# A change to a kernel

A Trainium2 kernel in raw Bass. Each change is traced through the code before it is run; then its result is given, and at the end why.

## The inputs

From the reference program:

~~~python
D_MODEL = 2048
BATCH = 1
SEQ = 256
DEPTH = 1
DEC_BATCH = 8
DEC_SEQ = 8
PAST_LEN = 256
PAGE_SIZE = 128
GLA_HEADS = 4
GLA_DK = 128
GLA_DV = 256
GLA_GATE_RANK = 16
GLA_TAU = 16.0
GLA_CHUNK = 64
GLA_WIDTH = GLA_HEADS * GLA_DV
NSA_HEADS = 16
NSA_KV = 4
NSA_GROUP = NSA_HEADS // NSA_KV
NSA_HD = 64
NSA_WIDTH = NSA_HEADS * NSA_HD
CMP_LEN = 32
CMP_STRIDE = 16
CMP_HIDDEN = 2 * NSA_HD
SEL_LEN = 64
SEL_TOPN = 16
WINDOW = 512
Q_BLOCK = 128
ROPE_THETA = 10000.0
MIX_WIDTH = GLA_WIDTH + NSA_WIDTH
D_FF = 5632
LN_EPS = 1e-5
ALPHA = (2.0 * DEPTH) ** 0.25
BETA = (8.0 * DEPTH) ** -0.25
NEG = -1e30
SPLIT_SIZES = (GLA_HEADS * GLA_DK, GLA_HEADS * GLA_DK, GLA_WIDTH, GLA_GATE_RANK, GLA_WIDTH,
               NSA_WIDTH, NSA_KV * NSA_HD, NSA_KV * NSA_HD, NSA_KV * NSA_HD, NSA_KV * NSA_HD,
               NSA_KV * NSA_HD, NSA_KV * NSA_HD, NSA_HEADS * 3)
IN_WIDTH = sum(SPLIT_SIZES)
SPLIT_POINTS = tuple(int(p) for p in np.cumsum(SPLIT_SIZES)[:-1])
~~~

The reference program's inputs, by name, type and shape:

~~~text
x_prompt: float32 [1, 256, 2048]
x_sample: float32 [8, 8, 2048]
cache_cmp_kv: float32 [1, 20, 128, 2, 4, 64]
cache_slc_kv: float32 [1, 20, 128, 2, 4, 64]
cache_win_kv: float32 [1, 8, 256, 2, 4, 64]
state_gla: float32 [1, 8, 4, 128, 256]
page_table: int32 [8, 2]
w_ffn1_in: float32 [1, 2048, 11264]
w_ffn1_out: float32 [1, 5632, 2048]
w_in: float32 [1, 2048, 5696]
w_gla_gate2: float32 [1, 16, 512]
b_gla_gate2: float32 [1, 512]
gla_norm_g: float32 [1, 256]
cmp_pos: float32 [1, 2, 32, 64]
cmp_w1: float32 [1, 2, 2048, 128]
cmp_w2: float32 [1, 2, 128, 64]
w_out: float32 [1, 2048, 2048]
w_ffn2_in: float32 [1, 2048, 11264]
w_ffn2_out: float32 [1, 5632, 2048]
ln_g: float32 [1, 3, 2048]
ln_b: float32 [1, 3, 2048]
~~~

## The kernel

This version passes the check below. Parts that the changes do not touch are left out, as marked.

~~~python
from contextlib import ExitStack
import numpy as np
import concourse.bass as bass
from concourse import mybir
from concourse.alu_op_type import AluOpType as ALU
ACT = mybir.ActivationFunctionType
F32 = mybir.dt.float32
F32R = mybir.dt.float32r
U8 = mybir.dt.uint8
I32 = mybir.dt.int32
AX = mybir.AxisListType
P = 128
D = 2048
KD = D // P
TP, NB, TS = 256, 8, 8
T = TP + NB * TS
PAST, PAGE = 256, 128
NPG = PAST // PAGE
# ... lines 19 to 22 left out
GH, DV = 4, 256
NH, KV, G, HD = 16, 4, 4, 64
CL, CS = 32, 16
NC = (TP - CL) // CS + 1
# ... lines 27 to 31 left out
EPS = 1e-5
# ... lines 33 to 37 left out
T_GQ, T_GK, T_GV, T_GR, T_NQ, T_KV, NT = 0, 4, 8, 16, 24, 32, 44
T_OG = 0
K_ID, K_MEAN, K_RMS, K_ROT, K_COS, K_SIN = 0, 128, 256, 384, 512, 832
# ... lines 41 to 92 left out
def build(nc, A, O):
    ctx = ExitStack()
    with ctx:
        L = Layer()
        L.nc, L.A, L.O, L.ctx = nc, A, O, ctx
        L.scope = ctx
        def sem(name):
            return ctx.enter_context(nc.semaphore(name))
        def sb(name, shape, dt=F32, scope=None):
            return (scope or ctx).enter_context(nc.sbuf_tensor(name, shape, dt))
        L.sem, L.sb = sem, sb
        L.bank = [ctx.enter_context(nc.psum_tensor(f"bank{i}", [P, 512], F32)) for i in range(8)]
        L.cst = sb("cst", [P, K_ALL])
        L.lvl = sb("lvl", [P, LEVELS, T], U8)
        L.ln_gb = sb("ln_gb", [P, 2, 3, KD])
        L.xT = sb("xT", [P, KD, T])
        L.raw = [sb(f"raw{a}", [P, KD * P]) for a in range(2)]
        L.proj = sb("proj", [P, NT, T])
        L.gate = sb("gate", [P, T])
        L.hid = [sb(f"cmp_hid{n}", [P, NB + 1, KV, NC]) for n in range(2)]
        L.cmp_bias = sb("cmp_bias", [P, 2])
        L.table = sb("table", [1, NB * NPG], I32)
        L.loaded = [sem(f"loaded{a}") for a in range(2)]
        L.mixw_loaded = [sem(f"mixw_loaded{a}") for a in range(2)]
        L.hi = [sem(f"hi{a}") for a in range(2)]
        L.split = [sem(f"split{a}") for a in range(2)]
        L.multiplied = [sem(f"multiplied{a}") for a in range(2)]
        L.taken = [sem(f"taken{a}") for a in range(2)]
        L.added = [sem(f"added{a}") for a in range(2)]
        L.hidden_made = sem("hidden_made")
        L.cst_loaded = sem("cst_loaded")
        L.stored = sem("stored")
        L.sum_added = sem("sum_added")
        L.total = L.proj[:, 12]
        L.ln = {x: sem("ln_" + x) for x in ("mean", "centred", "squared", "summed", "root", "scaled",
                                            "shifted", "hi", "lo", "kept")}
        L.sums = 0
        L.n_stored = 0
        L.q = 0
        L.q_own = 0
        L.y = 0
        L.h = 0
# ... lines 135 to 137 left out
        projection(L, LayerNorm(L, 0), blocks)
        L.operands.close()
# ... lines 140 to 157 stand in the diff
        L.operands.close()
        write_outputs(L, LayerNorm(L, 2))
def open_operands(L, when):
    L.operands = ExitStack()
    L.xh = L.sb("xh_" + when, [P, KD, T], F32R, L.operands)
    L.xl = L.sb("xl_" + when, [P, KD, T], F32R, L.operands)
    L.wh = [L.sb(f"wh{a}_{when}", [P, KD * P], F32R, L.operands) for a in range(2)]
    L.wl = [L.sb(f"wl{a}_{when}", [P, KD * P], F32R, L.operands) for a in range(2)]
class LoadInputs:
    def __init__(self, L):
        self.L = L
# ... lines 169 to 174 left out
        self.turned, self.hi_made, self.bank_free, self.vectors_turned = (
            L.sem("x_" + x) for x in ("turned", "hi_made", "bank_free", "vectors_turned"))
    def sync(self, sp):
        L, A = self.L, self.L.A
# ... lines 179 to 186 left out
        L = self.L
        ident = L.cst[:, K_ID:K_ID + P]
# ... lines 189 to 201 left out
        L = self.L
# ... lines 203 to 214 left out
        L = self.L
# ... lines 216 to 228 left out
def multiply_unit(L, pe, q, a, nk, moving, first_wait=None):
# ... lines 230 to 258 left out
        self.L = L
        flat = L.proj[:].rearrange("p k t -> p (k t)")
        self.R = flat[:, 5120:9216].rearrange("p (b k m) -> p b k m", b=NB, k=KV)
        self.w1 = flat[:, 9216:11264].rearrange("p (l m) -> p l m", m=P)
        self.rows = [flat[:, 11264 + 512 * i:11776 + 512 * i].rearrange("p (k a d) -> p k a d", k=KV, a=2)
                     for i in range(4)]
        self.pos = flat[0:32, 13312:13440]
        self.posT = flat[:, 13440:13472]
        self.rows_in = [L.sem(f"blocks_rows_in{i}") for i in range(4)]
        self.w_in, self.table_in, self.pos_in = (L.sem("blocks_" + x) for x in ("w_in", "table_in", "pos_in"))
        self.turned, self.taken, self.hidden, self.acted, self.pos_turned, self.pos_taken = (
            L.sem("blocks_" + x) for x in ("turned", "taken", "hidden", "acted", "pos_turned", "pos_taken"))
        self.biased, self.bias_taken = L.sem("blocks_biased"), L.sem("blocks_bias_taken")
    def load_w1(self, sp, n):
        L = self.L
# ... lines 274 to 277 left out
        L = self.L
# ... lines 279 to 300 left out
        L = self.L
        ident = L.cst[:, K_ID:K_ID + P]
# ... lines 303 to 316 left out
        L, LT = self.L, CL // 2
# ... lines 318 to 333 left out
        L = self.L
# ... lines 335 to 346 left out
        L = self.L
# ... lines 348 to 353 left out
def ffn(L, name, w_in, w_out, before, side=None):
# ... lines 355 to 359 left out
    scope = ExitStack()
# ... lines 361 to 363 left out
        gate, up, hid = (L.proj[:, i] for i in range(3))
# ... lines 365 to 387 left out
            def _(dve):
                before.vector(dve, lambda a: split_unit(L, dve, q0, a, L.loaded, 16, own0, KD))
                for c in range(CH):
                    with dve.Fori(0 if c else 1, FC) as f:
                        split_pair(L, dve, f + (c * per + q0), L.loaded, 16, f + (c * per + own0), KD)
                    with dve.Fori(0, KD // 2) as n:
                        split_pair(L, dve, n + (c * per + (FC + q0)), L.loaded, 16,
                                   n + (c * per + (FC + own0)), FC)
# ... lines 396 to 499 left out
        self.L, self.n, self.last = L, n, n == 2
        self.t0 = n * KD
        self.sq, self.z, self.work = L.proj[:, 0:4], L.proj[:, 4:8], L.proj[:, 8:11]
# ... lines 503 to 510 left out
        L, ln, t0, ones = self.L, self.L.ln, self.t0, self.L.cst[:, K_MEAN:K_MEAN + P]
# ... lines 512 to 517 left out
        L, ln, t0, n, xT, z = self.L, self.L.ln, self.t0, self.n, self.L.xT, self.z
# ... lines 519 to 538 left out
        L, ln, t0, n, xT = self.L, self.L.ln, self.t0, self.n, self.L.xT
# ... lines 540 to 581 left out
    scope = ExitStack()
    with scope:
        w_small = L.sb("w_small", [P, KD, 80], scope=scope)
        cleared = L.sem("w_small_cleared")
# ... lines 586 to 609 left out
            def _(dve):
                dve.memset(w_small[:], 0.0).then_inc(cleared, 1)
                before.vector(dve, lambda a: split_unit(L, dve, q0, a, L.loaded, 16, own0, KD))
                with dve.Fori(1, 12) as i:
                    split_pair(L, dve, i + q0, L.loaded, 16, i + own0, KD)
                with dve.Fori(0, 4) as i:
                    split_pair(L, dve, i + (q0 + 12), q_loaded, 32, i, KD)
                with dve.Fori(0, 6) as i:
                    split_pair(L, dve, i + (q0 + 16), L.loaded, 16, i + (own0 + 12), KD)
# ... lines 619 to 634 left out
            def _(act):
                before.scalar(act)
                blocks.scalar_hidden(act, 1)
                with act.Fori(0, NP) as i:
                    for a in range(2):
                        act.wait_ge(L.multiplied[a], i + (q0 + 2))
                        act.activation(L.proj[:, bass.ds(i * 2 + a, 1), :],
                                       L.bank[a][:, 0:T].rearrange("p (o t) -> p o t", o=1),
                                       ACT.Copy).then_inc(L.taken[a], 1)
                act.wait_ge(small_mult, 1)
                act.activation(L.gate[64:80], L.bank[2][64:80, 0:T], ACT.Copy, scale=1.0 / ALPHA)
                act.activation(L.gate[0:48], L.bank[2][0:48, 0:T], ACT.Sigmoid, scale=1.0 / ALPHA
                               ).then_inc(small_taken, 1)
            @block.gpsimd
            def _(pool):
                before.gpsimd(pool)
    L.q += NP
    L.q_own += NP - 4
def turn_projection(L):
    nc, A, O, bank, proj = L.nc, L.A, L.O, L.bank, L.proj
    roped = [T_NQ + i for i in range(8)] + [T_KV + i for i in (0, 1, 4, 5, 8, 9)]
    NR = len(roped)
# ... lines 657 to 663 stand in the diff
        xc = L.sb("rope_xc", [P, 2, T], scope=scope)
        xs = L.sb("rope_xs", [P, 2, T], scope=scope)
        with nc.Block() as block:
# ... lines 667 to 690 left out
            def _(act):
                for i, (what, t, n) in enumerate(jobs):
                    act.wait_ge(turned, i + 1)
                    rows = P if t < 2 else T - TP
                    b = bank[2 + i % 4]
                    if what == "g":
                        act.activation(L.gate_tok[0:rows, t], b[0:rows, 0:48], ACT.Copy).then_inc(turned_out, 1)
                    else:
                        to = L.v_gla if what == "v" else L.kv_tok
                        act.activation(to[0:rows, t, n * 512:(n + 1) * 512], b[0:rows, :], ACT.Copy
                                       ).then_inc(turned_out, 1)
            @block.gpsimd
            def _(pool):
                for i, t in enumerate(roped):
                    if i >= 2:
                        pool.wait_ge(rope_done, i - 1)
                    pool.tensor_tensor(xc[:, i % 2], proj[:, t], L.cst[:, K_COS:K_COS + T], ALU.mult
                                       ).then_inc(by_cos, 1)
            @block.vector
            def _(dve):
                for i, t in enumerate(roped):
                    dve.wait_ge(rotated, i + 1)
                    dve.tensor_tensor(xs[:, i % 2], bank[i % 2][:, 0:T], L.cst[:, K_SIN:K_SIN + T],
                                      ALU.mult).then_inc(by_sin, 1)
                    dve.wait_ge(by_sin, i + 1)
                    dve.wait_ge(by_cos, i + 1)
                    dve.tensor_tensor(proj[:, t], xc[:, i % 2], xs[:, i % 2], ALU.add
# ... lines 718 to 723 stand in the diff
                L.n_stored += 1
                for t in range(3):
                    for n, what in enumerate(("cmp", "slc", "win")):
                        sp.wait_ge(turned_out, 6 + 3 * t + n + 1)
                        if t < 2:
                            dst = O[what + "_p"][0, 0, t * P:(t + 1) * P].rearrange("r s k d -> r (s k d)")
                            src = L.kv_tok[:, t, n * 512:(n + 1) * 512]
                            sp.dma_start(dst, src).then_inc(L.kv_stored, 16)
                        elif what != "win":
                            dst = O[what + "_s"][0].rearrange("b t s k d -> (b t) (s k d)")
                            sp.dma_start(dst, L.kv_tok[0:64, 2, n * 512:(n + 1) * 512]
                                         ).then_inc(L.kv_stored, 16)
                        else:
                            for b in range(NB):
                                dst = O["win_s"][0, b, PAST - TS:PAST].rearrange("t s k d -> t (s k d)")
# ... lines 739 to 741 left out
class Chain:
    def __init__(self, eng, sem):
        self.eng, self.sem, self.n = eng, sem, 0
    def __call__(self, ins):
        self.n += 1
        ins.then_inc(self.sem, 1)
    def settle(self):
        self.eng.wait_ge(self.sem, self.n)
def gla(L, s):
    nc, A, O, bank, proj = L.nc, L.A, L.O, L.bank, L.proj
    TT = GH * T
    NS = NB * TS
    gw2 = L.sb("gw2", [P, GH * P], scope=s)
    gb2 = L.sb("gb2", [P, GH], scope=s)
    norm_g = L.sb("norm_g", [P, 2], scope=s)
# ... lines 757 to 760 left out
    sq = L.sb("gla_sq", [P, 2 * GH, T], scope=s)
    QL = [L.sb("q_level", [P, GH, T], scope=s), sq[:, 0:GH]]
    KL = [L.sb("k_level", [P, GH, T], scope=s), sq[:, GH:2 * GH]]
    att = L.sb("gla_att", [P, GH, T], scope=s)
    attx = L.sb("gla_attx", [P, GH, P], scope=s)
# ... lines 766 to 775 stand in the diff
            sp.dma_start(gw2[64:80], A["w_gla_gate2"][0]).then_inc(w_loaded, 16)
            with nc.allow_non_contiguous_dma(reason="small vectors, feature-major"):
                sp.dma_start(gb2[:], A["b_gla_gate2"][0].rearrange("(h p) -> p h", p=P)).then_inc(w_loaded, 16)
                sp.dma_start(norm_g[:], A["gla_norm_g"][0].rearrange("(h p) -> p h", p=P)).then_inc(w_loaded, 16)
        @block.tensor
        def _(pe):
            pe.wait_ge(w_loaded, 48)
# ... lines 783 to 788 stand in the diff
            for h in range(GH):
                act.wait_ge(logit, h + 1)
                act.activation(B[:, h], bank[h][:, 0:T], ACT.Identity, bias=gb2[:, h:h + 1]).then_inc(biased, 1)
            act.wait_ge(biased, GH)
            act.activation(E[:], B[:], ACT.Abs).then_inc(act_s, 1)
            act.wait_ge(act_s, 1)
# ... lines 795 to 800 stand in the diff
            dve.wait_ge(act_s, 1)
# ... lines 802 to 806 left out
            dve.tensor_scalar(E[:], B[:], 1.0 / 16.0, None, ALU.mult).then_inc(dve_s, 1)
            dve.wait_ge(dve_s, 3)
            for h in range(GH):
                dve.tensor_tensor_scan(B[:, h], L.cst[:, K_RESET:K_RESET + T], E[:, h], 0.0,
                                       ALU.mult, ALU.add).then_inc(dve_s, 1)
            dve.tensor_scalar(proj[:, T_GQ:T_GQ + GH], proj[:, T_GQ:T_GQ + GH], P ** -0.5, None, ALU.mult
                              ).then_inc(dve_s, 1)
    diff, made_abs, made_e, made_q, made_k, scored, merged = (
        L.sem("gla_lv_" + x) for x in ("diff", "abs", "e", "q", "k", "scored", "merged"))
    turned, k_tok_made, o_ready, o_taken, eb_made, q_in = (
        L.sem("gla_o_" + x) for x in ("turned", "k_tok", "ready", "taken", "eb", "q_in"))
    k_made, st_mult, st_made, sp_ready, sp_taken, joined, squared, ms_ready = (
        L.sem("gla_s_" + x) for x in ("k", "mult", "made", "p_ready", "p_taken", "joined", "squared", "ms"))
    st_in = [L.sem(f"state_in{i}") for i in range(2)]
    st_out = [L.sem(f"state_out{i}") for i in range(2)]
    s0 = [L.raw[0][:, i * 1024:(i + 1) * 1024].rearrange("p (h v) -> p h v", h=GH) for i in range(2)]
    s_new = [L.raw[1][:, i * 1024:(i + 1) * 1024].rearrange("p (h v) -> p h v", h=GH) for i in range(2)]
    k_one = [L.sb(f"k_one{i}", [NS, GH * P], scope=s) for i in range(2)]
    EB = L.sb("decay_samples", [P, GH, NS], scope=s)
    QS = L.sb("q_samples", [P, GH, NS], scope=s)
# ... lines 827 to 832 stand in the diff
        @block.vector
        def _(dve):
# ... lines 835 to 885 left out
            for lv in range(1, LEVELS + 1):
# ... lines 887 to 889 left out
                if lv >= 2:
                    dve.wait_ge(scored, GH * (lv - 1))
                dve.tensor_tensor(QL[lv % 2][:], q, E_[lv % 2][:], ALU.mult).then_inc(made_q, 1)
# ... lines 893 to 898 left out
            for n in range(2 * GH):
                dve.wait_ge(o_taken, n + 1)
# ... lines 901 to 906 stand in the diff
                if b >= 2:
                    act.wait_ge(st_mult, GH * (b - 1))
                act.activation(k_one[b % 2][:], k_tok[0:NS, 2], ACT.Copy,
                               scale=L.cst[0:NS, K_SEQ + b:K_SEQ + b + 1]).then_inc(k_made, 1)
            act.activation(EB[:], B[:, :, TP:T], ACT.Exp).then_inc(eb_made, 1)
            for n in range(LEVELS + 1):
# ... lines 913 to 920 left out
                if n == 1:
                    for t in range(3):
                        rows = P if t < 2 else NS
# ... lines 924 to 930 left out
            for n in range(2 * GH):
                act.wait_ge(o_ready, n + 1)
                act.activation(og[:, n], bank[n % 4][:, 0:T], ACT.Copy).then_inc(o_taken, 1)
            for h in range(GH):
                act.wait_ge(joined, 2 * h + 2)
                act.activation(sq[:, 2 * h:2 * h + 2], og[:, 2 * h:2 * h + 2], ACT.Square).then_inc(squared, 1)
            for i in range(2):
# ... lines 938 to 943 stand in the diff
                pool.wait_ge(made_e, n + 1)
                if n == 2:
                    pool.wait_ge(turned, 3)
# ... lines 947 to 952 stand in the diff
                if b >= 2:
                    sp.wait_ge(st_made, GH * (b - 1))
                sp.dma_start(s0[b % 2], A["state_gla"][0, b].rearrange("h k v -> k h v")
# ... lines 956 to 970 left out
        def _(pe):
# ... lines 972 to 1034 left out
            for h in range(GH):
                for t in range(2):
                    mm = pe.matmul(bank[5 + h // 2][:, (h % 2) * DV:(h % 2 + 1) * DV],
                                   k_tok[:, t, h * P:(h + 1) * P], L.v_gla[:, t, h * DV:(h + 1) * DV],
                                   start=(t == 0), stop=(t == 1))
                if h % 2:
                    mm.then_inc(sp_ready, 1)
            pe.wait_ge(o_taken, 2 * GH)
            for h in range(GH):
                pe.wait_ge(squared, h + 1)
                for c in range(2):
# ... lines 1046 to 1168 stand in the diff
    ident = L.cst[:, K_ID:K_ID + P]
# ... lines 1170 to 1173 left out
    PR = [L.sb(f"probs{i}", [P, 2, GW], scope=s) for i in range(RING)]
# ... lines 1175 to 1180 stand in the diff
    table = L.table
    q_s = proj[:, T_KV:T_KV + 4].rearrange("p k t -> p (k t)")[:, 0:2 * NB * 2 * G * TS].rearrange(
        "p (h b a c) -> p h b a c", h=2, b=NB, a=2)
    items = [(p, a, g, qt) for qt in range(2) for p in range(2) for g in range(G) for a in range(2)]
    NP_, NI = len(items), len(items) + NB
# ... lines 1186 to 1193 left out
    scored, masked, maxed, exped, summed, weighed, turned, taken, out_ready, out_taken, filled = (
# ... lines 1195 to 1198 left out
    with nc.Block() as block:
        @block.sync
        def _(sp):
            def load(b, kv, buffer, landed):
                for g in range(NPG):
                    page = sp.value_load(table[0:1, b * NPG + g:b * NPG + g + 1], min_val=0,
                                         max_val=A["cache_slc_kv"].shape[1] - 1)
                    slc = A["cache_slc_kv"][0, bass.ds(page, 1), :, kv].rearrange("o r k d -> (o r) (k d)")
# ... lines 1207 to 1213 stand in the diff
                    load(b, 0, past_k[b % 2], k_in[b % 2])
                if b >= 1:
                    v = b - 1
                    if v >= 5:
                        sp.wait_ge(out_ready, NP_ + v - 4)
                    load(v, 1, past_v[v % 5], v_in[v % 5])
        @block.tensor
        def _(pe):
            def scores(i):
                if i >= 2:
                    pe.wait_ge(masked, 2 * (i - 1))
                main, small = bank[i % 2], bank[2 + i % 2]
                if i < NP_:
                    p, a, g, qt = items[i]
                    w = width(i)
                    r = slice(a * HD, (a + 1) * HD)
                    qT = proj[r, T_NQ + 4 * p + g, qt * P:(qt + 1) * P]
# ... lines 1231 to 1237 stand in the diff
                pe.wait_ge(filled, 6)
                c = TP + b * TS
                for p in range(2):
                    o = slice(64 * p, 64 * p + 64)
                    qT = q_s[:, p, b].rearrange("p a c -> p (a c)")
                    for n in range(2):
# ... lines 1244 to 1250 stand in the diff
                    pe.wait_ge(taken, 2 * turn_no[x])
                if x < 0:
                    b = -1 - x
                    pe.wait_ge(k_in[b % 2], 64 * (b // 2 + 1))
                    for n in range(2):
                        for p in range(2):
                            for g in range(NPG):
                                mm = pe.transpose(bank[4 + n][:, p * PAST + g * P:p * PAST + (g + 1) * P],
                                                  past_k[b % 2][:, n, g, p * P:(p + 1) * P], ident)
                    mm.then_inc(turned, 1)
# ... lines 1261 to 1272 left out
            def outputs(i):
# ... lines 1274 to 1276 left out
                pt = PT[i % 2]
                o_bank = bank[6 + i % 2]
                if i < NP_:
                    p, a, g, qt = items[i]
                    kv = 2 * p + a
                    o = o_bank[a * HD:(a + 1) * HD, 0:P]
                    chunks = width(i) // P
                    for n in range(2):
                        for c in range(chunks):
# ... lines 1286 to 1296 stand in the diff
                        for c in range(2):
# ... lines 1298 to 1306 stand in the diff
                if i < NI:
                    scores(i)
# ... lines 1309 to 1313 left out
        def _(dve):
            def weigh(i):
# ... lines 1316 to 1319 left out
                dve.reciprocal(st[:, 4], st[:, 3]).then_inc(summed, 1)
                dve.wait_ge(summed, 3 * i + 2)
                if i < NP_:
                    p, a, g, qt = items[i]
# ... lines 1324 to 1330 stand in the diff
                dve.tensor_scalar(w[:, 0, 0:wd], w[:, 0, 0:wd], st[:, 3, 1:2], None, ALU.mult)
                dve.tensor_scalar(w[:, 1, 0:wd], w[:, 1, 0:wd], st[:, 3, 2:3], None, ALU.mult)
                dve.tensor_scalar(wc[:], wc[:], st[:, 3, 0:1], None, ALU.mult).then_inc(weighed, 1)
            def take_scores(i):
                sc, scc, st = S[i % 2], S_cmp[i % 2], stat[i % RING]
                main, small = bank[i % 2], bank[2 + i % 2]
                dve.wait_ge(scored, i + 1)
# ... lines 1338 to 1347 left out
                else:
                    new = L.cst[:, K_NEW:K_NEW + 32].rearrange("p (n k) -> p n k", n=2)
                    dve.tensor_copy(sc[:, :, 0:PAST], main[:].rearrange("p (n k) -> p n k", n=2))
                    dve.tensor_tensor(sc[:, :, PAST:GW], small[:, 0:32].rearrange("p (n k) -> p n k", n=2), new,
                                      ALU.add).then_inc(masked, 1)
                    dve.tensor_tensor(scc[:], small[:, 32:48], L.cst[:, K_NEW + 32:K_NEW + 48], ALU.add
# ... lines 1354 to 1356 left out
                dve.tensor_reduce(st[:, 0, 0:1], scc[:], AX.X, ALU.max).then_inc(maxed, 1)
# ... lines 1358 to 1363 stand in the diff
                    weigh(0)
            dve.memset(q_s, 0.0).then_inc(filled, 1)
            dve.wait_ge(filled, 1)
            for p in range(2):
                for a in range(2):
                    r = slice(a * HD, (a + 1) * HD)
                    for g in range(G):
                        last = dve.tensor_copy(
                            q_s[r, p, :, a, g * TS:(g + 1) * TS],
                            proj[r, T_NQ + 4 * p + g, TP:T].rearrange("p (b t) -> p b t", t=TS))
                    last.then_inc(filled, 1)
            dve.sem_inc(filled, 1)
            for i in range(2, NI + 1):
# ... lines 1377 to 1382 stand in the diff
                act.wait_ge(maxed, 3 * i + 3)
                if i >= RING:
                    act.wait_ge(turned, turn_no[i - RING] + 1)
# ... lines 1386 to 1444 left out
    scope = ExitStack()
# ... lines 1446 to 1449 left out
            def _(sp):
                with sp.Fori(0, NP) as n:
                    for a in range(2):
                        sp.wait_ge(L.split[a], n + (q0 + 1))
                        cols = bass.ds(n * (2 * P) + a * P, P)
                        raw = L.raw[a][:].rearrange("p (k n) -> p k n", n=P)
                        sp.dma_start(raw[:, 0:8], gla_rows[:, :, cols]).then_inc(L.mixw_loaded[a], 16)
                        for h in range(2):
                            for half in range(2):
                                sp.dma_start(raw[half * HD:(half + 1) * HD, 8 + 4 * h:12 + 4 * h],
                                             nsa_rows[half, :, h, :, cols]).then_inc(L.mixw_loaded[a], 16)
            @block.scalar
            def _(act):
                for k in range(KD):
                    act.activation(L.xh[:, k], mix_tile(L, k), ACT.Copy).then_inc(hi_made, 1)
                with act.Fori(0, NP) as n:
                    take_parts(L, act, part, n + q0, n + y0, 1.0)
            @block.vector
            def _(dve):
                for k in range(KD):
                    dve.wait_ge(hi_made, k + 1)
                    dve.tensor_tensor(L.xl[:, k], mix_tile(L, k), L.xh[:, k].bitcast(F32), ALU.subtract
                                      ).then_inc(lo_made, 1)
                with dve.Fori(0, NP) as n:
                    split_pair(L, dve, n + q0, L.mixw_loaded, 5 * 16, n, KD)
            @block.tensor
            def _(pe):
                for a in range(2):
                    multiply_unit(L, pe, q0, a, KD, (L.xh, L.xl),
                                  (lambda pe, k: pe.wait_ge(lo_made, k + 1)) if a == 0 else None)
                with pe.Fori(1, NP) as n:
                    for a in range(2):
                        multiply_unit(L, pe, n + q0, a, KD, (L.xh, L.xl))
            @block.gpsimd
            def _(pool):
                add_last_parts(L, pool, part, q0, y0, sums0)
# ... lines 1486 to 1491 left out
    nc, O, bank = L.nc, L.O, L.bank
    turned, taken, y_out = L.sem("y_turned"), L.sem("y_taken"), L.sem("y_out")
    ident = L.cst[:, K_ID:K_ID + P]
    rows = [P, P, T - TP]
# ... lines 1496 to 1499 left out
            def _(pe):
                norm.tensor(pe)
                for c in range(4):
                    norm.ready(pe, 4 * c + 3)
                    for t in range(3):
                        i = 3 * c + t
                        if i >= 4:
                            pe.wait_ge(taken, i - 3)
                        for j in range(4):
                            mm = pe.transpose(bank[4 + i % 4][0:rows[t], j * P:(j + 1) * P],
                                              L.xT[:, 4 * c + j, t * P:t * P + rows[t]], ident)
                        mm.then_inc(turned, 1)
            @block.scalar
            def _(act):
                norm.scalar(act)
            @block.vector
            def _(dve):
                norm.vector(dve, None)
                for i in range(12):
                    c, t = i // 3, i % 3
                    dve.wait_ge(turned, i + 1)
                    dve.tensor_copy(y[t][0:rows[t], c * 512:(c + 1) * 512], bank[4 + i % 4][0:rows[t], :]
                                    ).then_inc(taken, 1)
            @block.sync
            def _(sp):
                for half in range(2):
                    cols = slice(half * (D // 2), (half + 1) * (D // 2))
                    for t in range(3):
                        sp.wait_ge(taken, 6 * half + 4 + t)
                        dst = O["y_p"][0, t * P:(t + 1) * P, cols] if t < 2 else \
                            O["y_s"].rearrange("b t d -> (b t) d")[:, cols]
                        sp.dma_start(dst, y[t][0:rows[t], cols]).then_inc(y_out, 16)
                sp.wait_ge(y_out, 6 * 16)
                sp.wait_ge(L.stored, 16 * L.n_stored)
# ... lines 1534 to 1536 left out
_OUTS = [("y_p", (1, TP, D)), ("y_s", (NB, TS, D)),
# ... lines 1538 to 1547 left out
    A = {n: nc.dram_tensor("in_" + n, a.shape, mybir.dt.from_np(a.dtype), kind="ExternalInput").ap()
         for n, a in arrays.items()}
    O = {n: nc.dram_tensor("out_" + n, shape, F32, kind="ExternalOutput").ap() for n, shape in _OUTS}
# ... lines 1551 to 1553 left out
~~~

## The check

Each version is built for the chip and then run in the instruction-level simulator with its race detector on. The run must end, and the outputs must be finite and agree with the reference within bounds. A version can fail by a data race, a semaphore race, a deadlock, NaN or inf, wrong values, a read of memory that it has not written, or a refusal by the build. The simulator fills memory that was never written with NaN and refuses most reads of bytes that still belong to an earlier tile. The race detector takes semaphore waits and drains, with what follows from them, as order. Queue order serves between TensorE's matmuls and transposes, except in the row-tile case below; on another engine it does not order a compute instruction's write after an earlier compute instruction's read, whatever the distance. It also counts as data races, when nothing orders them, two engines on one PSUM bank and 32-partition quadrant, reads included; two matmuls from different row tiles of one tiling mode into one bank and quadrant; and two Pool instructions in which different Q7 cores both read or both write the same 16 partitions, the cores being counted from each operand's start partition. A wait on an engine's compute instruction covers its earlier compute instructions. Most reads of SBUF or PSUM bytes last written under another tensor's name are refused, padding included.

## Change 1, to the kernel above

~~~diff
--- before.py
+++ after.py
@@ -140,18 +140,13 @@
         with ExitStack() as mixing:
             L.kv_tok = sb("kv_tok", [P, 3, 12 * P], scope=mixing)
             L.gate_tok = sb("gate_tok", [P, 3, 48], scope=mixing)
+            L.cmp_w2 = sb("cmp_w2", [P, 2, HD], scope=mixing)
             with ExitStack() as s:
                 L.v_gla = sb("v_gla", [P, 3, GH * DV], scope=s)
                 turn_projection(L)
                 gla(L, s)
             with ExitStack() as s:
-                L.k_cmp = sb("k_cmp", [P, NB + 1, 2, 16], scope=s)
-                L.v_small = sb("v_small", [16, 3, NB + 1, 256], scope=s)
-                L.gate_rows = sb("gate_rows", [P, NB, 3], scope=s)
-                with ExitStack() as s2:
-                    compress(L, s2)
-                with ExitStack() as s2:
-                    attention(L, s2)
+                attention(L, s)
         open_operands(L, "after")
         mix_projection(L)
         ffn(L, "ffn2", "w_ffn2_in", "w_ffn2_out", LayerNorm(L, 1))
@@ -657,7 +652,8 @@
     ident = L.cst[:, K_ID:K_ID + P]
     rotated, by_cos, by_sin, rope_done = (L.sem("rope_" + s) for s in ("rotated", "cos", "sin", "done"))
     turned, turned_out = L.sem("turned"), L.sem("turned_out")
-    L.kv_stored = L.sem("kv_stored")
+    L.kv_stored, L.cmp_w_in = L.sem("kv_stored"), L.sem("cmp_w_in")
+    L.cmp_w1 = [L.raw[n][:].rearrange("p (l m) -> p l m", m=P) for n in range(2)]
     jobs = [("v", t, n) for t in range(3) for n in range(2)] + \
            [("kv", t, n) for t in range(3) for n in range(3)] + [("g", t, 0) for t in range(3)]
     with ExitStack() as scope:
@@ -718,6 +714,10 @@
                                       ).then_inc(rope_done, 1)
             @block.sync
             def _(sp):
+                for n in range(2):
+                    sp.dma_start(L.cmp_w2[:, n], A["cmp_w2"][0, n]).then_inc(L.cmp_w_in, 16)
+                    sp.dma_start(L.cmp_w1[n], A["cmp_w1"][0, n].rearrange("(l p) m -> p l m", p=P)
+                                 ).then_inc(L.cmp_w_in, 16)
                 sp.dma_start(O["win_s"][0, :, 0:PAST - TS].rearrange("b r s k d -> b r (s k d)"),
                              A["cache_win_kv"][0, :, TS:PAST].rearrange("b r s k d -> b r (s k d)")
                              ).then_inc(L.stored, 16)
@@ -766,10 +766,13 @@
     k_tok = L.sb("k_tok", [P, 3, GH * P], scope=s)
     q = proj[:, T_GQ:T_GQ + GH]
     k = proj[:, T_GK:T_GK + GH]
+    gr = proj[:, T_GR:T_GR + 2 * GH]
     ident = L.cst[:, K_ID:K_ID + P]
     w_loaded = L.sem("gla_w_loaded")
     logit, biased, dve_s, act_s, pool_s = (L.sem("gla_" + x) for x in
                                            ("logit", "biased", "dve", "act", "pool"))
+    R = QL[0][:].rearrange("p h t -> p (h t)")[:, 0:2 * KV * P].rearrange("p (n k m) -> p n k m", n=2, k=KV)
+    paired, hidden, acted = (L.sem("cmp_" + x) for x in ("paired", "hidden", "acted"))
     with nc.Block() as block:
         @block.sync
         def _(sp):
@@ -783,6 +786,20 @@
             for h in range(GH):
                 pe.matmul(bank[h][:, 0:T], gw2[64:80, h * P:(h + 1) * P], L.gate[64:80, :],
                           start=True, stop=True).then_inc(logit, 1)
+            pe.wait_ge(L.cmp_w_in, 64)
+            for n in range(2):
+                pe.wait_ge(paired, 8 * (n + 1))
+                for l in range(CL // 2):
+                    mm = pe.matmul(bank[4 + n][:, 0:KV * NC], L.cmp_w1[n][:, l],
+                                   R[:, n, :, l:l + 8 * (NC - 1) + 1:8], start=(l == 0), stop=(l == CL // 2 - 1))
+                mm.then_inc(hidden, 1)
+        @block.gpsimd
+        def _(pool):
+            for n in range(2):
+                for kv in range(KV):
+                    for r in range(2):
+                        src = proj[kv % 2 * HD:(kv % 2 + 1) * HD, T_KV + 2 * n + kv // 2, r:TP:2]
+                        pool.tensor_copy(R[r * HD:(r + 1) * HD, n, kv], src).then_inc(paired, 1)
         @block.scalar
         def _(act):
             act.wait_ge(w_loaded, 48)
@@ -795,6 +812,11 @@
             act.activation(E[:], E[:], ACT.Exp, scale=-1.0).then_inc(act_s, 1)
             act.wait_ge(act_s, 2)
             act.activation(E[:], E[:], ACT.Ln, bias=1.0).then_inc(act_s, 1)
+            for n in range(2):
+                act.wait_ge(hidden, n + 1)
+                act.activation(L.hid[n][:, NB].rearrange("p k n -> p (k n)"), bank[4 + n][:, 0:KV * NC],
+                               ACT.Gelu_apprx_tanh, bias=L.cmp_bias[:, n:n + 1]).then_inc(acted, 1)
+            act.activation(gr, gr, ACT.Silu).then_inc(acted, 1)
         @block.vector
         def _(dve):
             dve.wait_ge(biased, GH)
@@ -827,6 +849,9 @@
     og = proj[:, T_GV:T_GV + 2 * GH]
     inter = bank[4]
     ms_bank = bank[0:4]
+    var_made, rooted = L.sem("gla_n_var"), L.sem("gla_n_root")
+    L.o_var, L.o_t = ([proj[:, at + h] for h in range(GH)] for at in (T_GQ, T_GK))
+    L.o_r = [proj[:, T_KV + 6 + 4 * (h // 2) + h % 2] for h in range(GH)]
     s_prompt = D_[1][:].rearrange("p h t -> p (h t)")[:, 0:GH * DV].rearrange("p (h v) -> p h v", h=GH)
     assert NB == LEVELS
     with nc.Block() as block:
@@ -901,6 +926,12 @@
                 o = og[:, n, TP:T].rearrange("p (b t) -> p b t", t=TS)
                 dve.tensor_tensor(o, o, inter[:].rearrange("p (b n t) -> p n b t", n=2 * GH, t=TS)[:, n],
                                   ALU.add).then_inc(joined, 1)
+            dve.wait_ge(ms_ready, 1)
+            for h in range(GH):
+                dve.tensor_scalar(L.o_var[h], ms_bank[h][:, 0:T], EPS, None, ALU.add).then_inc(var_made, 1)
+            for h in range(GH):
+                dve.wait_ge(rooted, h + 1)
+                dve.reciprocal(L.o_r[h], L.o_t[h])
         @block.scalar
         def _(act):
             def one_sequence(b):
@@ -938,6 +969,9 @@
                 act.wait_ge(sp_ready, i + 1)
                 act.activation(s_prompt[:, 2 * i:2 * i + 2], bank[5 + i][:].rearrange("p (h v) -> p h v", h=2),
                                ACT.Copy).then_inc(sp_taken, 1)
+            for h in range(GH):
+                act.wait_ge(var_made, h + 1)
+                act.activation(L.o_t[h], L.o_var[h], ACT.Sqrt).then_inc(rooted, 1)
         @block.gpsimd
         def _(pool):
             for n in range(LEVELS + 1):
@@ -947,6 +981,8 @@
                 if n >= 3:
                     pool.wait_ge(scored, GH * (n - 1))
                 pool.tensor_tensor(KL[n % 2][:], k, E_[n % 2][:], ALU.mult).then_inc(made_k, 1)
+            for n in range(2 * GH):
+                pool.tensor_scalar(gr[:, n], gr[:, n], norm_g[:, n % 2:n % 2 + 1], None, ALU.mult)
         @block.sync
         def _(sp):
             for b in range(NB):
@@ -1046,123 +1082,6 @@
                     mm = pe.matmul(ms_bank[h][:, 0:T], L.cst[:, K_RMS:K_RMS + P], sq[:, 2 * h + c],
                                    start=(c == 0), stop=(c == 1))
             mm.then_inc(ms_ready, 1)
-    v, r, t = QL[0][:], KL[0][:], att[:]
-    nd, na, silu = L.sem("gla_n_dve"), L.sem("gla_n_root"), L.sem("gla_n_silu")
-    with nc.Block() as block:
-        @block.scalar
-        def _(act):
-            act.wait_ge(nd, GH)
-            act.activation(t, v, ACT.Sqrt).then_inc(na, 1)
-            act.activation(sq[:], proj[:, T_GR:T_GR + 2 * GH], ACT.Silu).then_inc(silu, 1)
-        @block.vector
-        def _(dve):
-            ch = Chain(dve, nd)
-            for h in range(GH):
-                ch(dve.tensor_scalar(v[:, h], ms_bank[h][:, 0:T], EPS, None, ALU.add))
-            dve.wait_ge(na, 1)
-            for step in (lambda: dve.reciprocal(r, t),
-                         lambda: dve.tensor_tensor(t, v, r, ALU.mult),
-                         lambda: dve.tensor_tensor(t, t, r, ALU.mult),
-                         lambda: dve.tensor_scalar(t, t, -0.5, 1.5, ALU.mult, ALU.add),
-                         lambda: dve.tensor_tensor(r, r, t, ALU.mult)):
-                ch.settle()
-                ch(step())
-            ch.settle()
-            for n in range(2 * GH):
-                ch(dve.tensor_tensor(og[:, n], og[:, n], r[:, n // 2], ALU.mult))
-            ch.settle()
-            dve.wait_ge(silu, 1)
-            for n in range(2 * GH):
-                ch(dve.scalar_tensor_tensor(out=proj[:, T_OG + n], in0=og[:, n], scalar=norm_g[:, n % 2:n % 2 + 1],
-                                            in1=sq[:, n], op0=ALU.mult, op1=ALU.mult))
-            ch.settle()
-def compress(L, s):
-    nc, A, O, bank = L.nc, L.A, L.O, L.bank
-    NQ = NB + 1
-    LT = CL // 2
-    ident = L.cst[:, K_ID:K_ID + P]
-    hid, bias = L.hid, L.cmp_bias
-    rows = L.sb("cmp_rows", [P, 2, KV, 2, HD], scope=s)
-    R = L.sb("cmp_turned", [P, 2, KV, P], scope=s)
-    w1 = [L.raw[n][:].rearrange("p (l m) -> p l m", m=P) for n in range(2)]
-    w2 = L.sb("cmp_w2", [P, 2, HD], scope=s)
-    scratch = nc.dram_tensor("gate_scratch", [NB * TS, 48], F32, kind="Internal").ap()
-    w_in, rows_in, gate_out, small_in = (L.sem("cmp_" + x) for x in ("w", "rows_in", "gate", "small"))
-    turned, taken, cleared, hidden, acted, k_ready, v_ready, done = (
-        L.sem("cmp_" + x) for x in ("turned", "taken", "cleared", "hidden", "acted", "k", "v", "done"))
-    with nc.Block() as block:
-        @block.sync
-        def _(sp):
-            for g in range(NPG):
-                src = O["cmp_p"][0, 0, g * PAGE:(g + 1) * PAGE].rearrange("(m a) s k d -> m a (s k) d", a=2)
-                dst = rows[g * 64:(g + 1) * 64].rearrange("m s k a d -> m (s k) a d")
-                for r in range(2):
-                    sp.dma_start(dst[:, :, r], src[:, r]).then_inc(rows_in, 16)
-            for n in range(2):
-                sp.dma_start(w2[:, n], A["cmp_w2"][0, n]).then_inc(w_in, 16)
-                sp.dma_start(w1[n], A["cmp_w1"][0, n].rearrange("(l p) m -> p l m", p=P)).then_inc(w_in, 16)
-            sp.dma_start(scratch, L.gate_tok[0:64, 2]).then_inc(gate_out, 16)
-            sp.wait_ge(cleared, 2)
-            for g, what in ((0, "slc_s"), (1, "win_s")):
-                src = O[what][0, :, (PAST - TS if g else 0):(PAST if g else TS), 1]
-                sp.dma_start(L.v_small[8:16, g, 0:NB], src.rearrange("b t k d -> t b (k d)")
-                             ).then_inc(small_in, 16)
-            sp.wait_ge(gate_out, 16)
-            with nc.allow_non_contiguous_dma(reason="gates by (head, token)"):
-                for h in range(NH):
-                    sp.dma_start(L.gate_rows[h * TS:(h + 1) * TS],
-                                 scratch[:, 3 * h:3 * h + 3].rearrange("(b t) r -> t b r", t=TS)
-                                 ).then_inc(small_in, 16)
-            sp.wait_ge(small_in, 16 * (2 + NH))
-        @block.tensor
-        def _(pe):
-            pe.wait_ge(rows_in, 64)
-            for n in range(2):
-                for kv in range(KV):
-                    mm = pe.transpose(bank[n][:, kv * P:(kv + 1) * P],
-                                      rows[:, n, kv].rearrange("p a d -> p (a d)"), ident)
-                mm.then_inc(turned, 1)
-            pe.wait_ge(w_in, 64)
-            for n in range(2):
-                pe.wait_ge(taken, n + 1)
-                for l in range(LT):
-                    mm = pe.matmul(bank[4 + n][:, 0:KV * NC], w1[n][:, l],
-                                   R[:, n, :, l:l + 8 * (NC - 1) + 1:8], start=(l == 0), stop=(l == LT - 1))
-                mm.then_inc(hidden, 1)
-            pe.wait_ge(acted, 1)
-            for a in range(2):
-                mm = pe.matmul(bank[0][a * HD:(a + 1) * HD, 0:NQ * 2 * NC], w2[:, 0], hid[0][:, :, a:KV:2, :],
-                               start=True, stop=True)
-            mm.then_inc(k_ready, 1)
-            pe.wait_ge(acted, 2)
-            for b in range(NQ):
-                if b >= 2:
-                    pe.wait_ge(done, b)
-                for kv in range(KV):
-                    mm = pe.matmul(bank[6 + b % 2][0:NC, kv * HD:(kv + 1) * HD], hid[1][:, b, kv],
-                                   w2[:, 1], start=True, stop=True)
-                mm.then_inc(v_ready, 1)
-        @block.scalar
-        def _(act):
-            for n in range(2):
-                act.wait_ge(turned, n + 1)
-                act.activation(R[:, n].rearrange("p k m -> p (k m)"), bank[n][:], ACT.Copy).then_inc(taken, 1)
-            for n in range(2):
-                act.wait_ge(hidden, n + 1)
-                act.activation(hid[n][:, NB].rearrange("p k n -> p (k n)"), bank[4 + n][:, 0:KV * NC],
-                               ACT.Gelu_apprx_tanh, bias=bias[:, n:n + 1]).then_inc(acted, 1)
-        @block.vector
-        def _(dve):
-            dve.memset(L.k_cmp[:], 0.0).then_inc(cleared, 1)
-            dve.memset(L.v_small[:], 0.0).then_inc(cleared, 1)
-            dve.wait_ge(k_ready, 1)
-            dve.wait_ge(cleared, 2)
-            dve.tensor_copy(L.k_cmp[:, :, :, 0:NC],
-                            bank[0][:, 0:NQ * 2 * NC].rearrange("p (b k n) -> p b k n", b=NQ, k=2)
-                            ).then_inc(done, 1)
-            for b in range(NQ):
-                dve.wait_ge(v_ready, b + 1)
-                dve.tensor_copy(L.v_small[0:NC, 2, b], bank[6 + b % 2][0:NC, 0:256]).then_inc(done, 1)
 def attention(L, s):
     nc, A, O, bank, proj = L.nc, L.A, L.O, L.bank, L.proj
     mix = proj[:, T_NQ:T_NQ + 8]
@@ -1175,6 +1094,13 @@
     PR_cmp = [L.sb(f"probs_cmp{i}", [P, 16], scope=s) for i in range(RING)]
     PT = [L.sb(f"probs_turned{i}", [P, 7, P], scope=s) for i in range(2)]
     stat = [L.sb(f"stat{i}", [P, 5, 3], scope=s) for i in range(RING)]
+    k_cmp = L.sb("k_cmp", [P, NB + 1, 2, 16], scope=s)
+    v_small = L.sb("v_small", [16, 3, NB + 1, 256], scope=s)
+    gate_rows = L.sb("gate_rows", [P, NB, 3], scope=s)
+    scratch = nc.dram_tensor("gate_scratch", [NB * TS, 48], F32, kind="Internal").ap()
+    gate_out, small_in, cleared, k_ready, v_ready, v_done, o_step = (
+        L.sem("cmp_" + x) for x in ("gate", "small", "cleared", "k", "v", "done", "o_step"))
+    NQ = NB + 1
     past_k = [L.sb(f"past_rows_k{i}", [P, 2, NPG, 256], scope=s) for i in range(2)]
     past_v = [L.sb(f"past_rows_v{i}", [P, 2, NPG, 256], scope=s) for i in range(5)]
     KT = [L.raw[i][:, 0:4 * PAST].rearrange("p (n a k) -> p n a k", n=2, a=2) for i in range(2)]
@@ -1207,7 +1133,19 @@
                     win = A["cache_win_kv"][0, b, g * P:(g + 1) * P, kv].rearrange("r k d -> r (k d)")
                     for n, src in enumerate((slc, win)):
                         sp.dma_start(buffer[:, n, g], src).then_inc(landed, 16)
+            sp.dma_start(scratch, L.gate_tok[0:64, 2]).then_inc(gate_out, 16)
             for b in range(NB + 1):
+                if b == 2:
+                    for g, what in ((0, "slc_s"), (1, "win_s")):
+                        src = O[what][0, :, (PAST - TS if g else 0):(PAST if g else TS), 1]
+                        sp.dma_start(v_small[8:16, g, 0:NB], src.rearrange("b t k d -> t b (k d)")
+                                     ).then_inc(small_in, 16)
+                    sp.wait_ge(gate_out, 16)
+                    with nc.allow_non_contiguous_dma(reason="gates by (head, token)"):
+                        for h in range(NH):
+                            sp.dma_start(gate_rows[h * TS:(h + 1) * TS],
+                                         scratch[:, 3 * h:3 * h + 3].rearrange("(b t) r -> t b r", t=TS)
+                                         ).then_inc(small_in, 16)
                 if b < NB:
                     if b >= 2:
                         sp.wait_ge(turned, turn_no[-1 - (b - 2)] + 1)
@@ -1231,7 +1169,7 @@
                     for n in range(2):
                         pe.matmul(main[:, n * w:(n + 1) * w], qT, proj[r, T_KV + 4 + 4 * n + p, 0:w],
                                   start=True, stop=True)
-                    pe.matmul(small[:, 32:48], qT, L.k_cmp[r, NB, p], start=True, stop=True).then_inc(scored, 1)
+                    pe.matmul(small[:, 32:48], qT, k_cmp[r, NB, p], start=True, stop=True).then_inc(scored, 1)
                     return
                 b = i - NP_
                 pe.wait_ge(taken, 2 * turn_no[-1 - b] + 2)
@@ -1244,7 +1182,7 @@
                         pe.matmul(main[o, n * 256:(n + 1) * 256], qT, KT[b % 2][:, n, p], start=True, stop=True)
                         pe.matmul(small[o, 16 * n:16 * n + 16], qT, proj[:, T_KV + 4 + 4 * n + p, c - TS:c + TS],
                                   start=True, stop=True)
-                    mm = pe.matmul(small[o, 32:48], qT, L.k_cmp[:, b, p], start=True, stop=True)
+                    mm = pe.matmul(small[o, 32:48], qT, k_cmp[:, b, p], start=True, stop=True)
                 mm.then_inc(scored, 1)
             def turn(x):
                 if turn_no[x]:
@@ -1286,11 +1224,12 @@
                             at = (3 + 2 * n) * 256 + kv * HD
                             pe.matmul(o, L.kv_tok[:, c, at:at + HD], pt[:, chunks * n + c],
                                       start=(n == 0 and c == 0), stop=False)
-                    pe.matmul(o, L.v_small[:, 2, NB, kv * HD:(kv + 1) * HD], pt[0:16, 6],
+                    pe.matmul(o, v_small[:, 2, NB, kv * HD:(kv + 1) * HD], pt[0:16, 6],
                               start=False, stop=True).then_inc(out_ready, 1)
                     return
                 b = i - NP_
                 pe.wait_ge(v_in[b % 5], 64 * (b // 5 + 1))
+                pe.wait_ge(small_in, 16 * (2 + NH))
                 for p in range(2):
                     o, q = o_bank[:, p * 64:(p + 1) * 64], slice(64 * p, 64 * p + 64)
                     for n in range(2):
@@ -1298,9 +1237,21 @@
                             pe.matmul(o, past_v[b % 5][:, n, c, p * P:(p + 1) * P], pt[:, 2 * n + c, q],
                                       start=(n == 0 and c == 0), stop=False)
                     for n in range(3):
-                        mm = pe.matmul(o, L.v_small[:, n, b, p * P:(p + 1) * P], pt[0:16, 4 + n, q],
+                        mm = pe.matmul(o, v_small[:, n, b, p * P:(p + 1) * P], pt[0:16, 4 + n, q],
                                        start=False, stop=(n == 2))
                 mm.then_inc(out_ready, 1)
+            for a in range(2):
+                mm = pe.matmul(bank[0][a * HD:(a + 1) * HD, 0:NQ * 2 * NC], L.cmp_w2[:, 0],
+                               L.hid[0][:, :, a:KV:2, :], start=True, stop=True)
+            mm.then_inc(k_ready, 1)
+            for b in range(NQ):
+                if b >= 4:
+                    pe.wait_ge(v_done, b - 3)
+                for kv in range(KV):
+                    mm = pe.matmul(bank[4 + b % 4][0:NC, kv * HD:(kv + 1) * HD], L.hid[1][:, b, kv],
+                                   L.cmp_w2[:, 1], start=True, stop=True)
+                mm.then_inc(v_ready, 1)
+            pe.wait_ge(v_done, NQ)
             for i in range(NI + LAG + 1):
                 if 0 <= i + 1 - NP_ < NB:
                     turn(-1 - (i + 1 - NP_))
@@ -1324,7 +1275,8 @@
                     h = (2 * p + a) * G + g
                     gt = L.gate_tok[:, qt, 3 * h:3 * h + 3]
                 else:
-                    gt = L.gate_rows[:, i - NP_]
+                    dve.wait_ge(small_in, 16 * (2 + NH))
+                    gt = gate_rows[:, i - NP_]
                 dve.tensor_tensor(st[:, 3], st[:, 4], gt, ALU.mult).then_inc(summed, 1)
                 dve.wait_ge(summed, 3 * i + 3)
                 wd = width(i)
@@ -1358,6 +1310,14 @@
                 dve.wait_ge(maxed, 3 * i + 2)
                 dve.tensor_scalar(st[:, 1], st[:, 0], FLOOR, -(HD ** -0.5), ALU.max, ALU.mult
                                   ).then_inc(maxed, 1)
+            dve.memset(k_cmp[:], 0.0).then_inc(cleared, 1)
+            dve.wait_ge(k_ready, 1)
+            dve.wait_ge(cleared, 2)
+            dve.tensor_copy(k_cmp[:, :, :, 0:NC],
+                            bank[0][:, 0:NQ * 2 * NC].rearrange("p (b k n) -> p b k n", b=NQ, k=2))
+            for b in range(NQ):
+                dve.wait_ge(v_ready, b + 1)
+                dve.tensor_copy(v_small[0:NC, 2, b], bank[4 + b % 4][0:NC, 0:256]).then_inc(v_done, 1)
             for i in range(2):
                 take_scores(i)
                 if i == 1:
@@ -1377,6 +1337,24 @@
                 if i < NI:
                     take_scores(i)
                 weigh(i - 1)
+        @block.gpsimd
+        def _(pool):
+            pool.memset(v_small[:, 2], 0.0).then_inc(cleared, 1)
+            pool.memset(v_small[0:8, 0:2], 0.0)
+            ch = Chain(pool, o_step)
+            var, t, r = L.o_var, L.o_t, L.o_r
+            for step in (lambda h: pool.tensor_tensor(t[h], var[h], r[h], ALU.mult),
+                         lambda h: pool.tensor_tensor(t[h], t[h], r[h], ALU.mult),
+                         lambda h: pool.tensor_scalar(t[h], t[h], -0.5, 1.5, ALU.mult, ALU.add),
+                         lambda h: pool.tensor_tensor(r[h], r[h], t[h], ALU.mult)):
+                for h in range(GH):
+                    ch(step(h))
+                ch.settle()
+            for n in range(2 * GH):
+                ch(pool.tensor_tensor(proj[:, T_OG + n], proj[:, T_GV + n], r[n // 2], ALU.mult))
+            ch.settle()
+            for n in range(2 * GH):
+                pool.tensor_tensor(proj[:, T_OG + n], proj[:, T_OG + n], proj[:, T_GR + n], ALU.mult)
         @block.scalar
         def _(act):
             def exps(i):
~~~

### Trace

1. The diff in order.
- build: `L.cmp_w2` goes into the mixing scope; `compress` goes; `attention(L, s)` stays.
- turn_projection: semaphore `cmp_w_in`, views `L.cmp_w1` over `L.raw`, four weight DMAs.
- gla, first block: `gr`, `R` over `QL[0]`, semaphores `paired`, `hidden`, `acted`; Pool copies, PE matmuls into banks 4 and 5, Gelu into `L.hid`, Silu in place.
- gla, second block: `o_var` (proj 0..3), `o_t` (4..7), `o_r` (T_KV+6, 7, 10, 11); DVE, ACT and Pool tails.
- The old norm block and `compress` are removed.
- attention: `k_cmp`, `v_small`, `gate_rows`, seven semaphores; SP loads at `b == 2`; a PE prologue; DVE clears and copies; a new Pool body with two memsets and the norm chain.

2. Weights. Four DMAs of 16 give 64, and PE has `pe.wait_ge(L.cmp_w_in, 64)`. The wait asks for the full total, so no partial fill can meet it. Next writers of `raw` are `s0` and `s_new` in the second gla block, after the block that reads the weights. `cmp_w2` is read again only in attention, later still. Closed.

3. `R`. Is its size legal? `QL[0]` holds 4*320 = 1280 columns; `R` takes 2*4*128 = 1024. First trip n=0, kv=0, r=0: proj partitions 0:64, index 32, tokens 0, 2, .. 254, 128 values, into R partitions 0:64. Middle trip n=0, kv=3, r=1: partitions 64:128, index 33, odd tokens, into 64:128. Last trip n=1, kv=3, r=1: index 35. This equals the old transposition of rows (a d) by m. PE reads `l:l+113:8`; at l=15 the end is 128. `paired` reaches 8 after n=0 and 16 after n=1, as waited.

4. Pool cores in those copies. Sources starting at 64 are always read by core 0 at 64:80, and destinations starting at 64 are always written by core 0 at 64:80. Sources starting at 0 likewise keep core 0 on 0:16. No pair of these copies puts two cores on one group. Full-width Pool operations stand in other blocks.

5. First-block PSUM. Logits use banks 0..3 and the hidden products banks 4 and 5, 60 columns each. ACT reads after `hidden` n+1. Whether left-out lines of this block touch `QL[0]` is not printed.

6. Norm pieces in gla. Could `o_var` overwrite `q` too early? DVE waits `ms_ready`; PE gave it after `squared` and `o_taken`, and its score products stand before in the same stream and consumed the DVE and Pool products of q and k. ACT writes `o_t` over `k` only after `var_made`, which follows. `o_r` sits on the feature-major value tiles 38, 39, 42, 43, while attention reads T_KV+4, 5, 8, 9 and takes values from `kv_tok`. DVE reads `o_t` after `rooted` h+1. ACT reading banks 5 and 6 meets no DVE read of banks 0..3.

7. Pool norm chain in attention. Each of four steps does four heads and then `ch.settle()`, so a write never precedes an unsettled read. The T_OG writes land on 0..7, over `o_var` and `o_t`, both settled; sources are T_GV (8..15) and r. Then `settle`, then multiplication by T_GR in place. All operands are SBUF and start at partition 0. PE and DVE in the printed attention lines do not touch 0..23. Closed.

8. PE prologue in attention. Key product: bank 0, 9*2*15 = 270 columns, two 64-partition halves. For v: b=0..3 use banks 4..7 freely; b=4 waits `v_done` 1, which is the copy of b=0 from bank 4; b=8 waits 5, the copy of b=4. Then `pe.wait_ge(v_done, NQ)` is 9. DVE writes `k_cmp` before those copies, so that wait covers it too, and `scores(0)` may use bank 0. No cycle: DVE needs only `k_ready`, `cleared` and `v_ready`.

9. `cleared`. Increments: DVE memset of `k_cmp`, and `pool.memset(v_small[:, 2], 0.0).then_inc(cleared, 1)`. DVE waits 2, the total of both, so the value 2 proves both. The copies into `v_small[0:NC, 2, b]` follow. PE's prompt read `v_small[:, 2, NB, ...]` is ordered through `v_done`.

10. Who orders the second memset? `pool.memset(v_small[0:8, 0:2], 0.0)` carries no increment and stands after the increment of `cleared`; a wait on an engine's compute instruction covers only earlier ones. Its readers are in `outputs`, for sample b: `pe.matmul(o, v_small[:, n, b, p * P:(p + 1) * P], pt[0:16, 4 + n, q], ...)` with n=0 and 1, partitions 0:16. At the first sample, i = NP_ = 32, b=0, n=0, the read covers partitions 0:8 written by that memset.
PE's waits before it are `v_in`, `small_in` and `v_done`. `small_in` comes from SP DMAs into `v_small[8:16, ...]` and `gate_rows`, and SP waits nothing from Pool. `v_done` comes from DVE, which waited `cleared` only. Later Pool instructions increment `o_step`, whose waits are Pool's own `settle`.
Could an unseen line close it? `o_step` and `cleared` are new names of attention, so unchanged left-out lines there cannot wait on them. In the removed `compress`, one memset of all `v_small` had an increment and a block end before attention. Now the block end comes after the reads. The Trainium skill's overview states that engines run in parallel and synchronise only through semaphores. So Pool's write and PE's read of the same bytes have no order.

11. Other uses of `v_small`. The DMAs write partitions 8:16 and the memset 0:8, so they are disjoint. Both memsets run on core 0. `small_in` totals 16*(2+16) = 288, and both waiters ask for 288. `gate_rows` is read by DVE after that wait. The SP wait for `gate_out` has its DMA issued first. Whether the stores of `slc_s` and `win_s` have ended by then rests on lines left out.

12. Weighing. The unordered pair in step 10 exists on every schedule, although in time the memset comes long before sample outputs, so values would probably be right and only the detector would object. Nothing printed fails before it: the build operands look legal and no wait is unmet. The forecast is a data race between Pool's memset of `v_small[0:8, 0:2]` and PE's read of it.

Verdict before the run: it fails with a data race (chance of passing: 7 in 100).

### Result

The version failed with a data race.

~~~text
RaceCondition: Single-core race (core 0)
READ(v_small) without proper synchronization with prior op WRITE(v_small) which is Pool instruction #295, but this READ is only synchronized with Pool instructions through #294.
Prior Instruction I-7145 :  PL Memset out=[dt.float32@v_small_set:[[6912, 8], [1, 4608]]] mode=Const constant=0 
Current Instruction I-6076 :  PE Matmult out=[dt.float32@bank6_set:[[512, 128], [1, 64]]] in=[dt.float32@probs_turned0_set+512:[[896, 16], [1, 64]], dt.float32@v_small_set:[[6912, 16], [1, 128]]] start_tensor_calc=False stop_tensor_calc=False tile_size=(32, 128) tile_position=(0, 0) 
~~~

## Trying a fix

Step 10 found this fault: Pool instruction #295 is `pool.memset(v_small[0:8, 0:2], 0.0)`, the PE read I-6076 is the sample product, and #294 is the memset counted by `cleared`. The repair must put #295 under a wait that reaches PE; issuing it before the counted memset does so.

~~~diff
--- before.py
+++ after.py
@@ -1340,6 +1340,6 @@
         @block.gpsimd
         def _(pool):
+            pool.memset(v_small[0:8, 0:2], 0.0)
             pool.memset(v_small[:, 2], 0.0).then_inc(cleared, 1)
-            pool.memset(v_small[0:8, 0:2], 0.0)
             ch = Chain(pool, o_step)
             var, t, r = L.o_var, L.o_t, L.o_r
~~~

With the order swapped, DVE's wait for `cleared` at 2 covers both Pool memsets, and `v_done` at 9 carries that order to PE before any sample output. Counts and space stay the same, and the two memsets write disjoint columns. The remaining risk is a second fault hidden behind this one, for instance in the Pool norm chain or a left-out line; the printed waits suggest none. Chance of passing: 88 in 100.

The patched version passed the check.

The run confirms that the new order passes the check; the patched version was not run on a chip. The patch cures the fault: DVE's wait for `cleared` at 2 now completes both Pool memsets, and `v_done` carries that to PE. It gives up one overlap: DVE's first copies also wait for the memset of `v_small[0:8, 0:2]`. Giving that memset its own increment would serve too, with DVE's wait then at 3.

## Why change 1 failed

The deciding rule is in the check's text: a wait on an engine's compute instruction covers that engine's earlier compute instructions, and so not a later one. Before the change, the memset of all `v_small` carried an increment, and the end of `compress`'s block stood between it and every read.

On a chip the order is missing too, and the Trainium skill's overview calls unsynchronised concurrent access a real hazard. But the memset waits on nothing and the read comes after 32 items, so stale bytes are unlikely (not run).

The trace in hindsight. The forecast was right, and step 10 decided it.

Step 10's list of PE's waits is incomplete: `masked`, `filled`, `taken`, `k_in`, `weighed` and `out_taken` also stand before the read, and by the message none of them covers the memset. Step 2's "again" is loose: the printed lines read `cmp_w2` in attention only.

Recounted: `cleared` totals 2, `small_in` 16*(2+16) = 288, `NP_` 2*2*4*2 = 32, the key product 9*2*15 = 270 columns, and the last R slice ends at 15+113 = 128. Steps 5 and 11 left open `QL[0]` and the stores of `slc_s` and `win_s`, which rest on lines left out; step 6 leaned on unprinted score products. The patched version keeps those lines and passed, so the check objects to none of them.

To carry over. When a clear loses the block end that ordered it, check that every reader on another engine still comes after each memset: behind a block end, or behind a wait, direct or carried through a third engine, that counts the memset itself or a later compute instruction or drain of the engine that issued it.
